# A change to a kernel

A Trainium2 kernel in raw Bass. Each change is traced through the code before it is run; then its result is given, and at the end why.

## The inputs

From the reference program:

~~~python
D_MODEL = 1024
BATCH = 1
SEQ = 1024
DEPTH = 1
DN_HEADS = 4
DN_DK = 128
DN_DV = 128
CONV_K = 4
CHUNK = 64
DSA_HEADS = 8
DSA_DH = 64
Q_RANK = 256
KV_RANK = 128
IDX_HEADS = 8
IDX_DIM = 64
TOPK_MAX = 256
Q_BLOCK = 128
NUM_BUCKETS = 32
MAX_DISTANCE = 128
MEM_LEN = 256
X_HEADS = 4
X_DH = D_MODEL // X_HEADS
D_FF = -(-8 * D_MODEL // (3 * 256)) * 256
EPS = 1e-6
DN_QK_W = DN_HEADS * DN_DK
DN_V_W = DN_HEADS * DN_DV
PROJ_SIZES = (DN_QK_W, DN_QK_W, DN_V_W, DN_V_W, DN_HEADS, DN_HEADS, Q_RANK, KV_RANK, IDX_DIM, IDX_HEADS)
PROJ_OUT = sum(PROJ_SIZES)
MIX_WIDTH = DN_V_W + DSA_HEADS * DSA_DH
DEPTH_2 = 2
D_MIX = D_MODEL
FOX_HEADS = 8
FOX_HEAD_DIM = 64
FOX_W = FOX_HEADS * FOX_HEAD_DIM
MLA_HEADS = 8
MLA_NOPE = 64
MLA_ROPE = 32
MLA_V = 64
MLA_W = MLA_HEADS * MLA_V
Q_LORA = 256
KV_LORA = 128
ROPE_THETA = 10000.0
IN_SIZES = (FOX_W, FOX_W, FOX_W, FOX_HEADS, FOX_W,
            Q_LORA, KV_LORA, MLA_ROPE, MLA_W)
_drawn_inputs = setup_inputs
def setup_inputs(seed=0):
    out = dict(first_inputs(seed))
    for name, value in second_inputs(seed + 1).items():
        if name != "x":
            out[name + "_2"] = value
    return out
def setup_inputs(seed=0):
    import zlib
    import numpy as np
    out = dict(_drawn_inputs(seed))
    spreads = {}
    factors = {'dn_norm_g': 6.552,
     'q_norm_g': 4.763,
     'kv_norm_g': 8.0,
     'kidx_ln_g': 4.658,
     'kidx_ln_b': 5.944,
     'g_xattn': 8.0,
     'g_mem': 8.0,
     'g_ffn': 4.178,
     'g_final': 3.095,
     'norm_g_2': 8.0,
     'b_ada_2': 5.47,
     'q_norm_g_2': 8.0,
     'w_uq_2': 2.744,
     'kv_norm_g_2': 8.0,
     'final_g_2': 2.782}
    for name, (base, spread) in spreads.items():
        noise = np.random.default_rng([zlib.crc32(name.encode()), seed]).standard_normal(out[name].shape)
        drawn = base * np.exp(spread * noise) if base else spread * noise
        out[name] = __import__('jax').numpy.asarray(drawn.astype(out[name].dtype))
    for name, factor in factors.items():
        out[name] = (out[name] * factor).astype(out[name].dtype)
    return out
~~~

## The kernel

This version passes the check below. Parts that the changes do not touch are left out, as marked.

~~~python
from contextlib import ExitStack, contextmanager
import numpy as np
import concourse.bass as bass
from concourse import mybir
F32 = mybir.dt.float32
F32R = mybir.dt.float32r
I32 = mybir.dt.int32
BF16 = mybir.dt.bfloat16
ALU = mybir.AluOpType
ACT = mybir.ActivationFunctionType
AX_X = mybir.AxisListType.X
ds = bass.ds
P = 128
BANK = 512
SEQ = 1024
D = 1024
KD = D // P
NT = SEQ // P
HALVES = SEQ // BANK
EPS = 1e-6
# ... lines 21 to 34 left out
KF = D_FF // P
# ... lines 36 to 59 left out
HANKEL = BAND + P
# ... lines 61 to 91 left out
def wait(eng, sem, value):
    if not isinstance(value, int) or value > 0:
        eng.wait_ge(sem, value)
# ... lines 95 to 105 left out
    def __init__(self, eng, sem):
        self.eng, self.sem, self.n = eng, sem, 0
# ... lines 108 to 111 left out
class Stage:
    def __init__(self, nc, scope):
        self.nc, self.scope, self.sems = nc, scope, []
    def sb(self, name, shape, dt=F32):
        return self.scope.enter_context(self.nc.sbuf_tensor(self.nc.get_next_instruction_name() + name, shape, dt))
    def ps(self, name, shape):
        return self.scope.enter_context(self.nc.psum_tensor(self.nc.get_next_instruction_name() + name, shape, F32))
    def sem(self, name):
        s = self.scope.enter_context(self.nc.semaphore(self.nc.get_next_instruction_name() + name))
        self.sems.append(s)
        return s
    def two(self, name):
        return [self.sem(f"{name}0"), self.sem(f"{name}1")]
# ... lines 125 to 133 left out
        st = Stage(nc, scope)
# ... lines 135 to 139 left out
    def __init__(self, weights):
        self.w = weights
# ... lines 142 to 145 left out
class TilesReady:
    def __init__(self, sem):
        self.sem = sem
# ... lines 149 to 159 stand in the diff
            if self.made:
                self.hi, self.lo = [ahead[0]] + self.hi, [ahead[1]] + self.lo
        else:
            self.raw, self.hi, self.lo = other.raw, other.hi, other.lo
        self.loaded, self.rounded = st.two("w_loaded"), st.two("w_rounded")
        self.ready, self.used = st.two("w_ready"), st.two("w_used")
        self.steps, self.dmas = Slots([1] * len(dmas)), Slots(dmas)
# ... lines 167 to 170 left out
    def load(self, sp, i, b, cols, pieces, kt=None):
# ... lines 172 to 174 left out
        raw = self.view(self.raw[s], kt or self.kt, cols)
        wait(sp, self.ready[s], self.steps.before(i, b))
        for at, n, src in pieces:
            sp.dma_start(raw[:, :, at:at + n], src).then_inc(self.loaded[s], 16)
    def split(self, pool, i, b, cols, kt=None):
# ... lines 180 to 193 left out
    def multiply(self, pe, i, b, cols, out, hi, lo, kt=None, norm=None):
        s, kt, nc = b % 2, kt or self.kt, self.nc
# ... lines 196 to 208 left out
def cols_of(w, col, n):
    return w.rearrange("(k p) n -> p k n", p=P)[:, :, ds(col, n)]
# ... lines 211 to 218 left out
        rows = [st.sb(f"rows{t}", [P, D]) for t in range(tiles)]
# ... lines 220 to 253 left out
    for _ in range(n):
        nc.tensor.matmul(out, stationary, moving, start=True, stop=True)
class InverseRoot:
    STEPS = 5
    def __init__(self, st, nc, const, tiles, scale, slots, groups=1, psum=None):
        self.nc, self.const, self.tiles, self.scale, self.groups, self.slots = nc, const, tiles, scale, groups, slots
        self.var, self.root, self.inv, self.fix = (st.sb(f"{n}_tok", [P, groups * tiles]) for n in ("var", "root", "inv", "fix"))
        self.sums, self.wide = psum or (st.ps("token_sums", [P, groups * tiles])[:, :], [st.ps(f"spread{s}", [P, tiles * P])[:, :] for s in range(self.slots)])
        self.row_sums = None
        self.summed, self.scaled, self.rooted = st.sem("summed"), st.sem("scaled_sums"), st.sem("rooted")
        self.step, self.spread, self.read = st.sem("root_step"), st.sem("spread"), st.sem("spread_read")
    def pe_sum(self, pe, g, squares):
        for t in range(self.tiles):
            at = g * self.tiles + t
            last = self.nc.tensor.matmul(self.sums[:, ds(at, 1)], squares[:, t * P:(t + 1) * P], self.const["c_ones"][:, 0:1], start=True, stop=True)
        last.then_inc(self.summed, 1)
    def act_root(self, act):
        act.wait_ge(self.scaled, 1)
        self.nc.scalar.activation(self.root[:, :], self.var[:, :], ACT.Sqrt).then_inc(self.rooted, 1)
    def dve_invert(self, dve):
        v = self.nc.vector
        if self.row_sums is None:
            dve.wait_ge(self.summed, self.groups)
        v.tensor_scalar(self.var[:, :], self.sums if self.row_sums is None else self.row_sums[:, :], self.scale, EPS, ALU.mult, ALU.add).then_inc(self.scaled, 1)
        self.dve_refine(dve)
# ... lines 279 to 286 left out
    def pe_spread(self, pe, g=0):
# ... lines 288 to 295 left out
    def __init__(self, st, nc, const, src, kt, n, gain, hi=None, lo=None, out=None, shift=None, scratch=None, psum=None, ssq=None, on_dve=False, row_sums=None):
        self.on_dve, self.ident = on_dve, const["c_ident"][:, :]
        self.nc, self.src, self.kt, self.gain, self.hi, self.lo, self.out, self.shift = nc, src, kt, gain, hi, lo, out, shift
        scratch = scratch or [st.sb(f"norm_scratch{s}", [P, n])[:, :] for s in range(4)]
        self.sq, self.ssq, self.normed, self.summed = scratch[0:2], scratch[2], scratch[0:4], ssq is not None or row_sums is not None
        if ssq is not None:
            self.ssq = ssq[:, :]
        self.ir = self.make_root(st, nc, const, n // P, 1.0 / (kt * P), psum and (psum[0], [psum[1]]))
        self.row_sums = self.ir.row_sums = row_sums
        self.squared, self.added = st.two("squared"), st.sem("added")
        self.scaled, self.rounded, self.split = st.sem("scaled"), st.sem("rounded"), st.two("split")
    def make_root(self, st, nc, const, tiles, scale, psum):
        return InverseRoot(st, nc, const, tiles, scale, 1, psum=psum)
    def on_pool(self, k):
        return k % 2 == 0 and self.shift is None and not self.on_dve
    def wait_tile(self, eng, k):
        eng.wait_ge(self.split[k % 2], k // 2 + 1)
# ... lines 313 to 316 left out
    def act_round(self, act, tiles=None):
# ... lines 318 to 324 left out
    def act(self, act):
        self.act_squares(act)
        self.ir.act_root(act)
        self.act_round(act)
    def pe_sum(self, pe):
        if self.row_sums is not None:
            return
        if not self.summed:
            pe.wait_ge(self.added, self.kt)
        self.ir.pe_sum(pe, 0, self.ssq)
    def pe(self, pe, unread):
        self.pe_sum(pe)
        keep_running(self.nc, 2, unread, self.ident, self.src[:, 0, 0:BANK])
        self.ir.pe_spread(pe)
        keep_running(self.nc, 4, unread, self.ident, self.src[:, 0, 0:BANK])
# ... lines 340 to 370 left out
    def dve(self, dve):
        self.dve_add(dve)
        self.ir.dve_invert(dve)
        self.dve_scale(dve)
    def pool(self, pool):
        for k in range(self.kt if self.out is None else 0):
            if self.on_pool(k):
                pool.wait_ge(self.rounded, k + 1)
                self.nc.gpsimd.tensor_tensor(self.lo[:, k, :], self.normed[k % 4], self.hi[:, k, :].bitcast(F32),
                                             ALU.subtract).then_inc(self.split[k % 2], 1)
class NormedTwice(Normed):
    def __init__(self, st, nc, const, src, kt, n, gain, hi, lo, shift, scratch, ssq, first_gain, ssq_gained):
        super().__init__(st, nc, const, src, kt, n, gain, hi=hi, lo=lo, shift=shift, scratch=scratch, ssq=ssq)
        self.const, self.ssq_gained, self.first_gain, self.second_gain = const, ssq_gained, first_gain, gain
        self.gain = st.sb("gains_of_both", [P, kt])
        self.gains_set, self.vars_set, self.first_spread, self.first_done = (st.sem(n) for n in ("gains_set", "vars_set", "first_spread", "first_done"))
    def make_root(self, st, nc, const, tiles, scale, psum):
        return InverseRoot(st, nc, const, tiles, scale, 1, groups=2, psum=psum)
    def pe_sum(self, pe):
        self.ir.pe_sum(pe, 0, self.ssq_gained)
        self.ir.pe_sum(pe, 1, self.ssq)
    def dve(self, dve):
        v, ir, n = self.nc.vector, self.ir, self.ir.tiles
# ... lines 394 to 402 left out
    def pe_first_spread(self, pe):
        n = self.ir.tiles
        pe.wait_ge(self.scaled, self.kt)
        for t in range(n):
            last = self.nc.tensor.matmul(self.ir.wide[0][:, t * P:(t + 1) * P], self.ir.inv[:, n + t:n + t + 1].to_broadcast([P, P]), self.ident, start=True, stop=True)
        last.then_inc(self.first_spread, 1)
    def dve_first(self, dve):
        dve.wait_ge(self.first_spread, 1)
# ... lines 411 to 416 stand in the diff
    return nc.vector.tensor_scalar(out, x, GRID_ROUND, GRID_ROUND, ALU.add, ALU.subtract)
class SquareSums:
    def __init__(self, st, nc, x_T, ssq, sq=None):
        self.nc, self.x_T, self.ssq = nc, x_T, ssq
        self.sq = sq or [st.sb(f"sum_sq{s}", [P, SEQ])[:, :] for s in range(2)]
        self.squared, self.added = st.two("sum_squared"), st.sem("sum_added")
    def act(self, act, i, b):
        wait(act, self.added, 2 * i + b - 1)
        self.nc.scalar.activation(self.sq[b], self.x_T[:, 2 * i + b, :], ACT.Square).then_inc(self.squared[b], 1)
# ... lines 426 to 435 left out
        rows = [st.sb(f"rows{s}", [P, D]) for s in range(2)]
        gain_row = st.sb("gain_row", [P, D])
        tps = [st.ps(f"tps{s}", [P, KD, P]) for s in range(2)]
        ir = InverseRoot(st, nc, const, NT, 1.0 / D, 0)
        gain_in, turned, scaled, stored = st.sem("gain_in"), st.two("turned"), st.two("scaled"), st.two("stored")
# ... lines 441 to 472 left out
class MemoryNorm:
    def __init__(self, st, nc, const, src, gain, hi, lo, rows):
        self.nc, self.const, self.src = nc, const, src
        self.rows = rows
        self.m_T = st.sb("m_T", [P, KD, MEM])
        self.tps, sums, wide = st.ps("m_tps", [P, KD, P]), st.ps("m_sums", [P, BANK]), st.ps("m_wide", [P, BANK])
        self.sums = sums
        self.row_in, self.turned, self.copied = st.two("m_row_in"), st.sem("m_turned"), st.sem("m_copied")
        self.norm = Normed(st, nc, const, src=self.m_T, kt=KD, n=MEM, gain=gain, hi=hi, lo=lo, psum=(sums[:, 0:MEM // P], wide[:, 0:MEM]), on_dve=True)
# ... lines 482 to 506 left out
    def dve(self, dve, j):
        if j == 2:
            self.norm.dve_add(dve)
        elif j == 4:
# ... lines 511 to 519 stand in the diff
        squares = SquareSums(st, nc, x_T, ssq)
        with nc.Block() as block:
            @block.sync
            def _(sp):
                for j in range(KD):
                    sw.load(sp, j // 2, j % 2, P, [(0, P, cols_of(w, j * P, P))])
# ... lines 526 to 537 stand in the diff
                    nc.scalar.activation(hi[:, k, :], y_T[:, k, :], ACT.Copy).then_inc(rounded, 1)
                for j in range(KD):
# ... lines 540 to 566 left out
class BlockAhead:
    def __init__(self, st, nc, const, w, ahead):
        self.nc, self.ones, self.w, (self.hi, self.lo) = nc, const["c_ones"], w, ahead
        self.raw = st.sb("ahead_raw", [P, KD * P])
        self.loaded, self.rounded = st.sem("ahead_loaded"), st.sem("ahead_rounded")
    def sp(self, sp):
        sp.dma_start(self.raw[:, :].rearrange("p (k n) -> p k n", k=KD), cols_of(self.w, 0, P)).then_inc(self.loaded, 16)
    def pool(self, pool):
        pool.wait_ge(self.loaded, 16)
        PIECE = 2 * P
        for n in range(KD * P // PIECE):
            part = slice(n * PIECE, (n + 1) * PIECE)
# ... lines 579 to 601 stand in the diff
        g_squared, g_added = st.two("g_squared"), st.sem("g_added")
        ada = Modulation(st, nc, dram, mods, [y_T[:, s, :] for s in range(Modulation.SLOTS)], y_T[:, 5, :])
        def added_before(i, n, h):
            return i * KD + HALVES * (n // 2 - 1) + h + 1
        def load(sp, i, s):
            f = 2 * i + s
            sw.load(sp, f, 0, P, [(0, P, cols_of(w_gate, f * P, P))])
            sw.load(sp, f, 1, P, [(0, P, cols_of(w_up, f * P, P))])
            wait(sp, d_ready[s], i)
# ... lines 611 to 630 stand in the diff
            f = 2 * i + s
            wait(pe, product, HALVES * f)
            sw.multiply(pe, f, 1, P, [p_u[:, h, :] for h in range(HALVES)], halves_of(hi), halves_of(lo))
# ... lines 634 to 638 left out
        def down_mm(pe, i):
# ... lines 640 to 646 left out
            for h in range(HALVES):
                pe.wait_ge(a_ready, HALVES * (2 * i + 1) + h + 1)
                for n in range(2):
                    down_part(n, h, 1, False, True).then_inc(down[n], 1)
            for n in range(2, KD):
                for h in range(HALVES):
# ... lines 653 to 655 left out
                    if (n, h) != (KD - 1, HALVES - 1):
# ... lines 657 to 666 stand in the diff
            for h in range(HALVES):
# ... lines 668 to 676 stand in the diff
                cols = slice(h * BANK, (h + 1) * BANK)
                nc.vector.tensor_tensor(act_f[:, cols], act_g[:, cols], p_u[:, h, :], ALU.mult).then_inc(product, 1)
            for h in range(HALVES):
                cols = slice(h * BANK, (h + 1) * BANK)
                dve.wait_ge(a_rounded, HALVES * f + h + 1)
                nc.vector.tensor_tensor(a_lo[s][:, cols], act_f[:, cols], a_hi[s][:, cols].bitcast(F32), ALU.subtract).then_inc(a_ready, 1)
        def add(dve, i):
# ... lines 684 to 692 left out
            for n, h in [(0, 0), (1, 0), (0, 1), (1, 1)] + [(n, h) for n in range(2, KD) for h in range(HALVES)]:
# ... lines 694 to 698 left out
                nc.vector.tensor_tensor(x_n, x_n, p_d[n % 2][:, h, :], ALU.add).then_inc(d_added[n % 2], 1)
# ... lines 700 to 703 left out
        with nc.Block() as block:
            @block.sync
# ... lines 706 to 712 stand in the diff
                load(sp, 1, 0)
                ada.sp(sp, 1)
                with sp.Fori(1, n_pairs - 1) as i:
# ... lines 716 to 722 left out
            def _(pool):
# ... lines 724 to 729 stand in the diff
                        nc.gpsimd.tensor_tensor(ssq_gained, gained[0], const["c_ones"][:, 0:1].to_broadcast([P, SEQ]), ALU.mult).then_inc(g_added, 1)
                    else:
                        pool.wait_ge(g_added, n)
# ... lines 733 to 740 stand in the diff
                    up_mm(pe, i, 1)
                    if not isinstance(i, int) or i < n_pairs - 1:
                        gate_mm(pe, i + 1, 0)
                    down_mm(pe, i)
                keep_running(nc, 20, p_u[:, 0, :], hi[:, 0, 0:P], hi[:, 0, 0:BANK])
            @block.scalar
# ... lines 747 to 752 stand in the diff
                    round_product(act, i, 0)
# ... lines 754 to 760 left out
                for n in range(KD):
                    act.wait_ge(d_added[n % 2], (n_pairs - 1) * KD + HALVES * (n // 2) + HALVES)
                    squares.act(act, n // 2, n % 2)
                    wait(act, g_added, n - 1)
                    nc.scalar.activation(gained[n % 2], x_T[:, n, :], ACT.Square, scale=next_gain[:, n:n + 1]).then_inc(g_squared[n % 2], 1)
# ... lines 766 to 778 stand in the diff
                    if first:
                        rope.dve_table(dve)
class Rope:
    PARTS, N = P // ROPE, SEQ * ROPE // P
    def __init__(self, st, nc, dram, turns_T, spare):
        self.nc, self.dram, self.turns_T = nc, dram, turns_T
        self.pos, self.ang, self.sin = (spare[:, n * self.N:(n + 1) * self.N] for n in range(3))
        self.freq, self.sign = st.sb("rope_freq", [P, 1]), st.sb("rope_sign", [P, 1])
        self.table_in, self.step, self.sines, self.stored = (st.sem(f"rope_{n}") for n in ("in", "step", "sines", "stored"))
# ... lines 788 to 818 left out
    def act(self, act):
        act.wait_ge(self.step, 8)
        self.nc.scalar.activation(self.sin, self.ang, ACT.Sin).then_inc(self.sines, 1)
        self.nc.scalar.activation(self.pos, self.ang, ACT.Sin, scale=0.5).then_inc(self.sines, 1)
    def sp_store(self, sp):
        sp.wait_ge(self.step, 11)
        for at, table in ((0, self.pos), (ROPE, self.sin), (2 * ROPE, self.pos), (3 * ROPE, self.sin)):
# ... lines 826 to 833 left out
        self.nc, self.dram, self.raw, self.c_row = nc, dram, raw, c_row
        self.mod, self.norm_gain, self.gain = mods
        self.w = dram["w_ada_2"].rearrange("l n k -> (l n) k")
        self.sums, self.part = st.sb("ada_sums", [P, LAYERS, self.TILES]), st.sb("ada_part", [P, self.SLOTS])
        self.bias = st.sb("ada_bias", [P, LAYERS, self.TILES])
        self.small_in, self.acted, self.gathered, self.biased = (st.sem(f"ada_{n}") for n in ("small_in", "acted", "gathered", "biased"))
        self.loaded, self.summed = ([st.sem(f"ada_{n}{s}") for s in range(self.SLOTS)] for n in ("loaded", "summed"))
# ... lines 841 to 844 left out
    def act(self, act):
        act.dma_start(self.c_row, self.dram["c_2"][0].partition_broadcast(P)).then_inc(self.small_in, 16)
        for layer in range(LAYERS):
            act.dma_start(self.bias[:, layer, :], self.dram["b_ada_2"][layer]).then_inc(self.small_in, 16)
            act.dma_start(self.norm_gain[:, layer, :], self.dram["norm_g_2"][layer]).then_inc(self.small_in, 16)
# ... lines 850 to 872 left out
    def __init__(self, st, nc, const, heads, widths, dv, probs, probs_T, mask=None, sparse=None, grid=None, order=None, turned=False):
        self.nc, self.const, self.widths, self.dv, self.mask, self.sparse = nc, const, widths, dv, mask, sparse
        self.nt = len(widths)
        self.tiles = order or list(range(self.nt))
# ... lines 877 to 881 left out
        self.probs, self.probs_T = probs, probs_T
        self.neg_max, self.sums, self.inv = st.sb("neg_max", [P, 4]), st.sb("sums", [P, 4]), st.sb("inv", [P, 4])
# ... lines 884 to 1050 left out
    def pool(self, pool, i):
        for u in range(self.n):
            s, head, t, w = self.unit(u)
            pool.wait_ge(self.on_grid[s], self.steps.after(i, u))
            self.nc.gpsimd.tensor_tensor(self.probs[u % self.depth][:, 0:w], self.probs[u % self.depth][:, 0:w], self.grid[u % self.depth][:, 0:w], ALU.subtract).then_inc(self.rest[s], 1)
# ... lines 1056 to 1184 left out
    def __init__(self, st, nc, b_f, const, scratch, acc, used):
        self.nc, self.const, self.b_f, self.scratch, self.acc, self.used = nc, const, b_f, scratch, acc, used
        self.z, self.t, self.m, self.cum = (st.sb(n, [H8, SEQ]) for n in ("z", "t", "m", "cum"))
        self.bias = st.sb("bias", [H8, 1])
        self.bias_in, self.softplus, self.running, self.stored = st.sem("bias_in"), st.sem("softplus"), st.sem("running"), st.sem("stored")
    def load(self, sp):
        sp.dma_start(self.bias[:, :], self.b_f).then_inc(self.bias_in, 16)
# ... lines 1192 to 1203 left out
    def dve(self, dve):
        own, v, m, cum = Own(dve, self.running), self.nc.vector, self.m, self.cum
        dve.wait_ge(self.softplus, 4)
        own(v.tensor_scalar(m[:, :], self.z[:, :], 0.0, None, ALU.min))
        own(v.tensor_tensor(m[:, :], m[:, :], self.t[:, :], ALU.subtract))
        own(v.tensor_tensor_scan(cum[:, :], self.const["c_ones"][0:H8, 0:1].to_broadcast([H8, SEQ]), m[:, :], 0.0, ALU.mult, ALU.add))
# ... lines 1210 to 1713 left out
def latents_stage(nc, const, dram, norms, misc_T, key_T, head_w, db_da, bias_rows, qw):
    with stage(nc) as st:
# ... lines 1716 to 1731 left out
        with nc.Block() as block:
# ... lines 1733 to 1800 left out
            def _(act):
# ... lines 1802 to 1807 left out
                for n in norms:
                    n.act_round(act)
                act.wait_ge(small_in, 32)
                act.wait_ge(returned, 1)
# ... lines 1812 to 1818 stand in the diff
    ON_ACT = [1, 3, 5]
    ON_DVE = [r for r in range(NS) if r not in ON_ACT]
    parts = [(t, at, min((t + 1) * P - at, BANK)) for t in tiles for at in range(0, (t + 1) * P, BANK)]
    units = [(n, t, at, w) for n in range(PAIRS) for t, at, w in parts]
    BITS = 31
# ... lines 1824 to 1830 stand in the diff
        count, negative, sign, slope, base, level, signs, ties, left = (small(n) for n in (
# ... lines 1832 to 1850 left out
        with nc.Block() as block:
# ... lines 1852 to 1927 left out
            def _(dve):
# ... lines 1929 to 1999 left out
                for r, t in enumerate(tiles):
# ... lines 2001 to 2006 left out
                    own(v.tensor_tensor_scan(running[:, 0:w], const["c_ones"][:, 0:1].to_broadcast([P, w]), junk[r % 2][:, 0:w], 0.0, ALU.mult, ALU.add))
# ... lines 2008 to 2014 stand in the diff
    with stage(nc) as st:
        two = lambda n, shape, dt=F32: [st.sb(f"{n}{s}", shape, dt) for s in range(2)]
        w_raw, w_hi, w_lo = st.sb("w_raw", [P, KQ, P]), st.sb("w_hi", [P, KQ, P], F32R), st.sb("w_lo", [P, KQ, P], F32R)
        w_uk, w_uv = two("w_uk", [P, P]), two("w_uv", [P, 2, DH])
        flip, flip_r = st.sb("flip", [P, P]), st.sb("flip_r", [P, P], F32R)
        band = two("band", [P, H8, BAND])
        q_abs = [two(f"q_abs{s}", [P, SEQ]) for s in range(2)]
# ... lines 2022 to 2028 stand in the diff
        PT = [st.ps(f"PT{s}", [P, BANK]) for s in range(2)]
        O, aux = st.ps("O", [P, GROUP, P]), st.ps("aux", [P, BANK])
        small_in, w_in, latent_in, band_in = st.sem("small_in"), st.sem("w_in"), st.two("latent_in"), st.sem("band_in")
# ... lines 2032 to 2880 left out
    def act(self, act, i, b):
        wait(act, self.added, 2 * i + b - 1)
        self.nc.scalar.activation(self.sq[b], self.x_T[:, (2 * i + b + KD // 2) % KD, :], ACT.Square).then_inc(self.squared[b], 1)
def delta_project_stage(nc, const, dram, w, o_T, gates, y_T, hi_T, lo_T, x_T, ssq, saved, memory):
    HALF = KD // 2
    with stage(nc) as st:
# ... lines 2887 to 2898 left out
        with nc.Block() as block:
# ... lines 2900 to 2964 left out
            def _(dve):
# ... lines 2966 to 2983 left out
                for p in range(KD):
                    if p % HALF == 0:
                        dve.wait_ge(x_back[p // HALF], 16)
                    dve.wait_ge(sw.used[p % 2], p // 2 + 1)
                    x_n, sums = x_T[:, column(p), :], acc[p % 2][:, :, :].rearrange("p h n -> p (h n)")
                    v.tensor_tensor(x_n, x_n, sums, ALU.add).then_inc(added[p % 2], 1)
                    if p > 0:
# ... lines 2991 to 2997 stand in the diff
    STEPS = SEQ // WIDE
    UNITS = X_HEADS * STEPS
    BLOCKS, PIECES = 6, 8
    ALL = BLOCKS * X_HEADS
    K0, K1, V0, V1, Q0, Q1, Q0_REST, Q1_REST = range(PIECES)
    with stage(nc) as st:
        two = lambda n, shape, dt=F32: [st.sb(f"{n}{s}", shape, dt) for s in range(2)]
# ... lines 3005 to 3011 stand in the diff
        norm = Normed(st, nc, const, hi=hi, lo=lo, psum=(VT[:, 0:NT], S[:, :, :].rearrange("p h n -> p (h n)")), on_dve=True, **norm)
        w_in, w_rounded, w_ready = st.two("w_in"), st.sem("w_rounded"), st.sem("w_ready")
# ... lines 3014 to 3016 left out
        product, inverted, probs_ready = st.sem("product"), st.sem("inverted"), st.sem("probs_ready")
# ... lines 3018 to 3031 left out
        with nc.Block() as block:
# ... lines 3033 to 3192 left out
            def _(dve):
# ... lines 3194 to 3206 left out
                def divide(u):
# ... lines 3208 to 3212 left out
                    dve.wait_ge(product, 2 * (u + 1))
                    v.reciprocal(inv[:, o, :], sums[:, o, :]).then_inc(inverted, 1)
# ... lines 3215 to 3217 left out
                norm.dve(dve)
# ... lines 3219 to 3231 stand in the diff
        bias_rows = nc.dram_tensor("bias_rows", (2, H8, HANKEL), F32, kind="Internal").ap()
        w = dram["w_in"][0]
        gates = sb("dn_gates", [P, DN_HEADS, SEQ])
        head_w, db_da = sb("head_w", [P, NT, H8]), sb("db_da", [P, NT, 2 * DN_HEADS])
# ... lines 3236 to 3244 left out
        with nc.sbuf_tensor("h_hi", [P, KD, SEQ], F32R) as hi, nc.sbuf_tensor("h_lo", [P, KD, SEQ], F32R) as lo:
# ... lines 3246 to 3251 left out
            ], save=(saved, x_T[:, :, :]), norm=dict(src=x_T, kt=KD, n=SEQ, gain=gains["g_mix"], row_sums=row_sums,
                                                     scratch=[y_T[:, s, :] for s in range(4)] + [v_T[:, 0, :]]))
            late = ExitStack()
            qw = v_T[:, 2, :].rearrange("p (k n) -> p k n", k=KQ), late.enter_context(nc.sbuf_tensor("qw_hi", [P, KQ, PAIRS * P], F32R))[:, :, :]
            latents_stage(nc, const, dram, [
# ... lines 3257 to 3287 stand in the diff
        saved = nc.dram_tensor("saved_x2", (P, KD, SEQ), F32, kind="Internal").ap()
        for layer in range(LAYERS):
            w = dram["w_in_2"][layer]
            mod, gain, lat_gain = mods[0][:, layer, :], mods[2][:, layer, :], lat_gains[:, layer, :]
            first = dict(first_gain=gains["g_final"], ssq_gained=ssq_gained) if layer == 0 else None
            with nc.sbuf_tensor(f"h2_hi{layer}", [P, KD, SEQ], F32R) as h2_hi:
                lat_hi, lat_lo, ahead = h2_hi[:, 0:KQ + 1, :], h2_hi[:, KQ + 1:2 * (KQ + 1), :], (h2_hi[:, KD - 2, :], h2_hi[:, KD - 1, :])
                with nc.sbuf_tensor(f"lat{layer}", [P, KQ + 3, SEQ], F32) as lat:
                    norm = dict(src=x_T, kt=KD, n=SEQ, gain=gain, shift=mod, scratch=[lat[:, s, :] for s in range(KQ + 3)], ssq=ssq)
                    with nc.sbuf_tensor(f"h2_lo{layer}", [P, KD, SEQ], F32R) as lo, nc.sbuf_tensor(f"v_hi{layer}", [P, KD, P], F32R) as v_hi, \
                            nc.sbuf_tensor(f"v_lo{layer}", [P, KD, P], F32R) as v_lo:
# ... lines 3299 to 3305 left out
def build(nc, dram, out):
    with ExitStack() as ctx:
# ... lines 3308 to 3311 left out
        gains = {n: sb(n, list(dram[n].shape)) for n in names}
        lat_gains = sb("lat_gains", [P, LAYERS, KQ + 1])
        layer_gains = [(lat_gains[:, layer, at:end], dram[n][layer]) for layer in range(LAYERS) for n, at, end in (("q_norm_g_2", 0, KQ), ("kv_norm_g_2", KQ, KQ + 1))]
        row_sums = sb("row_sums", [P, NT])
# ... lines 3316 to 3324 stand in the diff
    return np.ascontiguousarray(a.reshape(-1, P).T)
# ... lines 3326 to 3345 left out
~~~

## The check

Each version is built for the chip and then run in the instruction-level simulator with its race detector on. The run must end, and the outputs must be finite and agree with the reference within bounds. A version can fail by a data race, a semaphore race, a deadlock, NaN or inf, wrong values, a read of memory that it has not written, or a refusal by the build. The simulator fills memory that was never written with NaN and refuses most reads of bytes that still belong to an earlier tile.

## Change 1, to the kernel above

~~~diff
--- before.py
+++ after.py
@@ -149,11 +149,11 @@
     def wait_tile(self, eng, k):
         eng.wait_ge(self.sem, k + 1)
 class SplitWeights:
-    def __init__(self, st, nc, kt, dmas, ones, other=None, width=P, ahead=None):
+    def __init__(self, st, nc, kt, dmas, ones, other=None, width=P, ahead=None, lent=None):
         self.nc, self.kt, self.ones, self.made = nc, kt, ones, ahead is not None
         self.mark = st.sb("w_mark", [P, 2]) if self.made else None
         if other is None:
-            self.raw = [st.sb(f"w_raw{s}", [P, kt * width]) for s in range(2)]
+            self.raw = ([] if lent is None else [lent]) + [st.sb(f"w_raw{s}", [P, kt * width]) for s in range(0 if lent is None else 1, 2)]
             first = 1 if self.made else 0
             self.hi = [st.sb(f"w_hi{s}", [P, kt * width], F32R) for s in range(first, 2)]
             self.lo = [st.sb(f"w_lo{s}", [P, kt * width], F32R) for s in range(first, 2)]
@@ -411,6 +411,32 @@
         for k in range(self.kt):
             x = self.src[:, k, :]
             self.nc.vector.scalar_tensor_tensor(out=x, in0=x, scalar=self.first_gain[:, k:k + 1], in1=self.ir.wide[0], op0=ALU.mult, op1=ALU.mult).then_inc(self.first_done, 1)
+class SplitWithGain:
+    def __init__(self, st, nc, const, src, kt, n, gain, hi, lo, psum, ssq, root):
+        self.nc, self.src, self.kt, self.gain, self.hi, self.lo, self.ssq, self.root = nc, src, kt, gain, hi, lo, ssq, root
+        self.ir = InverseRoot(st, nc, const, n // P, 1.0 / (kt * P), 1, psum=(psum[0], [psum[1]]))
+        self.rounded, self.split, self.root_out = st.sem("gained_rounded"), st.sem("gained_split"), st.sem("root_out")
+    def wait_tile(self, eng, k):
+        eng.wait_ge(self.split, k + 1)
+    def act_round(self, act, tiles):
+        for k in tiles:
+            self.nc.scalar.activation(self.hi[:, k, :], self.src[:, k, :], ACT.Copy, scale=self.gain[:, k:k + 1]).then_inc(self.rounded, 1)
+    def act(self, act):
+        self.act_round(act, range(3))
+        self.ir.act_root(act)
+        self.act_round(act, range(3, self.kt))
+    def act_keep_root(self, act):
+        act.wait_ge(self.ir.spread, 1)
+        self.nc.scalar.activation(self.root, self.ir.wide[0], ACT.Copy).then_inc(self.root_out, 1)
+    def dve_rest(self, dve, tiles):
+        for k in tiles:
+            dve.wait_ge(self.rounded, k + 1)
+            self.nc.vector.scalar_tensor_tensor(out=self.lo[:, k, :], in0=self.src[:, k, :], scalar=self.gain[:, k:k + 1], in1=self.hi[:, k, :].bitcast(F32),
+                                                op0=ALU.mult, op1=ALU.subtract).then_inc(self.split, 1)
+    def dve(self, dve):
+        self.dve_rest(dve, range(4))
+        self.ir.dve_invert(dve)
+        self.dve_rest(dve, range(4, self.kt))
 GRID = 0.25
 GRID_ROUND = 1.5 * 2.0 ** 23 * GRID
 def to_grid(nc, out, x):
@@ -511,9 +537,10 @@
             self.norm.ir.dve_invert(dve)
         elif j == 6:
             self.norm.dve_scale(dve)
-def project_stage(nc, const, w, y_T, hi, lo, x_T, ssq, gate=None, saved=None, ahead=None):
+def project_stage(nc, const, w, y_T, hi, lo, x_T, ssq, gate=None, saved=None, ahead=None, following=None):
     with stage(nc) as st:
         sw = SplitWeights(st, nc, KD, [1, 1], const["c_ones"], ahead=ahead)
+        next_rounded = st.sem("next_rounded")
         acc = [st.ps(f"acc{s}", [P, HALVES, BANK]) for s in range(2)]
         rounded, added, x_back = st.sem("y_rounded"), st.two("added"), st.sem("x_back")
         y_split = TilesReady(st.sem("y_split"))
@@ -526,12 +553,21 @@
                     if j == 1:
                         if saved is not None:
                             sp.dma_start(x_T[:, :, :], saved).then_inc(x_back, 16)
+                if following is not None:
+                    sw.load(sp, KD // 2, 0, P, [(0, P, cols_of(following[0], 0, P))])
             @block.gpsimd
             def _(pool):
                 for j in range(KD):
                     if j == 1 and ahead is not None:
                         pool.wait_ge(y_split.sem, KD - 2)
                     sw.split(pool, j // 2, j % 2, P)
+                if following is not None:
+                    _, next_hi, next_lo = following
+                    pool.wait_ge(sw.loaded[0], 16 * (KD // 2 + (0 if sw.made else 1)))
+                    pool.wait_ge(y_split.sem, KD)
+                    nc.gpsimd.tensor_tensor(next_hi, sw.raw[0][:, :], const["c_ones"][:, 0:1].to_broadcast([P, KD * P]), ALU.mult).then_inc(next_rounded, 1)
+                    pool.wait_ge(next_rounded, 1)
+                    nc.gpsimd.tensor_tensor(next_lo, sw.raw[0][:, :], next_hi.bitcast(F32), ALU.subtract)
             @block.scalar
             def _(act):
                 for k in range(KD):
@@ -579,23 +615,24 @@
             self.nc.gpsimd.tensor_tensor(self.hi[:, part], self.raw[:, part], self.ones[:, 0:1].to_broadcast([P, PIECE]), ALU.mult).then_inc(self.rounded, 1)
             pool.wait_ge(self.rounded, n + 1)
             self.nc.gpsimd.tensor_tensor(self.lo[:, part], self.raw[:, part], self.hi[:, part].bitcast(F32), ALU.subtract)
-def ffn_stage(nc, const, w_gate, w_up, w_down, hi, lo, x_T, norm, dram, mods, y_T, turns_T, next_gain, ssq, ssq_gained):
+def ffn_stage(nc, const, w_gate, w_up, w_down, hi, lo, x_T, gain, dram, mods, y_T, turns_T, next_gain, ssq, ssq_gained, ahead, down_tiles, products):
     with stage(nc) as st:
-        sw = SplitWeights(st, nc, KD, [1, 1], const["c_ones"])
+        sw = SplitWeights(st, nc, KD, [1, 1], const["c_ones"], ahead=ahead)
         d_raw = [st.sb(f"d_raw{s}", [P, D]) for s in range(2)]
-        d_hi = [st.sb(f"d_hi{s}", [P, D], F32R) for s in range(2)]
-        d_lo = [st.sb(f"d_lo{s}", [P, D], F32R) for s in range(2)]
+        d_hi = [down_tiles[0], st.sb("d_hi1", [P, D], F32R)]
+        d_lo = [down_tiles[1], st.sb("d_lo1", [P, D], F32R)]
         act_g, act_f = st.sb("act_g", [P, SEQ]), st.sb("act_f", [P, SEQ])
-        a_hi = [st.sb(f"a_hi{s}", [P, SEQ], F32R) for s in range(2)]
-        a_lo = [st.sb(f"a_lo{s}", [P, SEQ], F32R) for s in range(2)]
+        a_hi, a_lo = products[0:2], products[2:4]
         p_g, p_u = st.ps("p_g", [P, HALVES, BANK]), st.ps("p_u", [P, HALVES, BANK])
         p_d = [st.ps(f"p_d{s}", [P, HALVES, BANK]) for s in range(2)]
         d_loaded, d_rounded, d_ready = st.two("d_loaded"), st.two("d_rounded"), st.two("d_ready")
         gated, product, a_rounded, a_ready = st.sem("gated"), st.sem("product"), st.sem("a_rounded"), st.sem("a_ready")
+        g_scaled, g_rooted = st.sem("g_scaled"), st.sem("g_rooted")
         down, d_added, d_used = st.two("down"), st.two("d_added"), st.sem("d_used")
         flat = lambda t: t[:, :, :].rearrange("p h n -> p (h n)")
         n_pairs = KF // 2
-        norm = Normed(st, nc, const, hi=hi, lo=lo, psum=(p_d[0][:, 0, 0:NT], flat(p_d[1])), **norm)
+        root = ssq_gained
+        norm = SplitWithGain(st, nc, const, x_T, KD, SEQ, gain, hi, lo, (p_d[0][:, 0, 0:NT], flat(p_d[1])), ssq, root)
         rope = Rope(st, nc, dram, turns_T, y_T[:, 4, :])
         squares = SquareSums(st, nc, x_T, ssq, [y_T[:, s, :] for s in (0, 1)])
         gained = [y_T[:, s, :] for s in (2, 3)]
@@ -611,20 +648,23 @@
             sp.dma_start(d_raw[s][:, :], w_down[ds(f * P, P), :]).then_inc(d_loaded[s], 16)
         def split(pool, i, s):
             f = 2 * i + s
-            if isinstance(f, int) and f == 0:
-                pool.wait_ge(norm.ir.step, norm.ir.STEPS)
             sw.split(pool, f, 0, P)
             if isinstance(f, int) and f == 0:
-                norm.pool(pool)
+                pool.wait_ge(norm.split, KD)
+            else:
+                root_gate(pool, f - 1)
             sw.split(pool, f, 1, P)
             pool.wait_ge(d_loaded[s], 16 * (i + 1))
             wait(pool, d_used, i)
             nc.gpsimd.tensor_tensor(d_hi[s][:, :], d_raw[s][:, :], const["c_ones"][:, 0:1].to_broadcast([P, D]), ALU.mult).then_inc(d_rounded[s], 1)
             pool.wait_ge(d_rounded[s], i + 1)
             nc.gpsimd.tensor_tensor(d_lo[s][:, :], d_raw[s][:, :], d_hi[s][:, :].bitcast(F32), ALU.subtract).then_inc(d_ready[s], 1)
+        def root_gate(pool, f):
+            pool.wait_ge(gated, f + 1)
+            nc.gpsimd.tensor_tensor(act_g[:, :], act_g[:, :], root, ALU.mult).then_inc(g_rooted, 1)
         def gate_mm(pe, i, s):
             f = 2 * i + s
-            wait(pe, gated, f)
+            wait(pe, g_scaled, f)
             sw.multiply(pe, f, 0, P, [p_g[:, h, :] for h in range(HALVES)], halves_of(hi), halves_of(lo),
                         norm=norm if isinstance(f, int) and f == 0 else None)
         def up_mm(pe, i, s):
@@ -657,10 +697,8 @@
                         last.then_inc(down[n % 2], 1)
             last.then_inc(d_used, 1)
         def silu(act, i, s):
-            f = 2 * i + s
-            act.wait_ge(sw.used[0], f + 1)
-            wait(act, product, HALVES * f)
-            nc.scalar.activation(act_g[:, :], flat(p_g), ACT.Silu).then_inc(gated, 1)
+            act.wait_ge(g_scaled, 2 * i + s + 1)
+            nc.scalar.activation(act_g[:, :], act_g[:, :], ACT.Silu).then_inc(gated, 1)
         def round_product(act, i, s):
             f = 2 * i + s
             wait(act, d_used, i)
@@ -668,9 +706,14 @@
                 cols = slice(h * BANK, (h + 1) * BANK)
                 act.wait_ge(product, HALVES * f + h + 1)
                 nc.scalar.activation(a_hi[s][:, cols], act_f[:, cols], ACT.Copy).then_inc(a_rounded, 1)
+        def scale_gate(dve, i, s):
+            f = 2 * i + s
+            dve.wait_ge(sw.used[0], f + 1)
+            wait(dve, product, HALVES * f)
+            nc.vector.tensor_tensor(act_g[:, :], flat(p_g), root, ALU.mult).then_inc(g_scaled, 1)
         def product_of(dve, i, s):
             f = 2 * i + s
-            dve.wait_ge(gated, f + 1)
+            dve.wait_ge(g_rooted, f + 1)
             dve.wait_ge(sw.used[1], f + 1)
             wait(dve, a_ready, HALVES * f)
             for h in range(HALVES):
@@ -706,7 +749,6 @@
             def _(sp):
                 load(sp, 0, 0)
                 load(sp, 0, 1)
-                sp.wait_ge(norm.ir.spread, 1)
                 rope.sp_load(sp)
                 sp.wait_ge(sw.used[0], 1)
                 ada.sp(sp, 0)
@@ -724,6 +766,7 @@
                 for i in both_ends(pool, n_pairs):
                     for s in range(2):
                         split(pool, i, s)
+                root_gate(pool, KF - 1)
                 for n in range(KD // 2):
                     pool.wait_ge(g_squared[n % 2], n // 2 + 1)
                     if n == 0:
@@ -733,8 +776,9 @@
                         nc.gpsimd.tensor_tensor(ssq_gained, ssq_gained, gained[n % 2], ALU.add).then_inc(g_added, 1)
             @block.tensor
             def _(pe):
-                norm.pe(pe, p_u[:, 0, :])
+                norm.ir.pe_sum(pe, 0, ssq)
                 gate_mm(pe, 0, 0)
+                norm.ir.pe_spread(pe)
                 for i in both_ends(pe, n_pairs):
                     up_mm(pe, i, 0)
                     gate_mm(pe, i, 1)
@@ -747,6 +791,7 @@
             def _(act):
                 ada.act(act)
                 norm.act(act)
+                norm.act_keep_root(act)
                 ada.act_row(act)
                 silu(act, 0, 0)
                 for i in both_ends(act, n_pairs):
@@ -766,13 +811,18 @@
             @block.vector
             def _(dve):
                 norm.dve(dve)
+                dve.wait_ge(norm.root_out, 1)
+                scale_gate(dve, 0, 0)
                 for i in both_ends(dve, n_pairs):
                     first = isinstance(i, int) and i == 0
                     product_of(dve, i, 0)
                     if first:
                         ada.dve(dve, 0, range(ada.SLOTS))
                     ada.dve(dve, i + 1, range(ada.SLOTS))
+                    scale_gate(dve, i, 1)
                     product_of(dve, i, 1)
+                    if not isinstance(i, int) or i < n_pairs - 1:
+                        scale_gate(dve, i + 1, 0)
                     if first:
                         rope.dve_angles(dve)
                     add(dve, i)
@@ -1812,7 +1862,7 @@
                 for h in range(2):
                     nc.scalar.activation(key_T[h * IDX_DIM:(h + 1) * IDX_DIM, :], back[0:IDX_DIM, :, :].rearrange("p h n -> p (h n)"),
                                          ACT.Identity, bias=b[:, :], scale=g[:, :])
-def index_stage(nc, const, dram, q_hi, q_lo, key_T, head_w, mask, masks, hi, lo, y_T, v_T, gates, spare, qw):
+def index_stage(nc, const, dram, q_hi, q_lo, key_T, head_w, mask, masks, hi, lo, y_T, v_T, gates, spare, qw, lent):
     tiles = range(SELECT_FROM, NT)
     width = [(t + 1) * P for t in tiles]
     NS = len(tiles)
@@ -1824,7 +1874,7 @@
     with stage(nc) as st:
         blocks = [(C_DQ, y_T[:, DN_HEADS:, :], ACT.Copy), (C_DK, y_T[:, 0:DN_HEADS, :], ACT.Copy), (C_DV, v_T, ACT.Copy), (C_DZ, gates, ACT.Silu)]
         NB = DN_HEADS * len(blocks)
-        dw = SplitWeights(st, nc, KD, [1] * len(blocks), const["c_ones"])
+        dw = SplitWeights(st, nc, KD, [1] * len(blocks), const["c_ones"], lent=lent)
         qw = [*qw, dw.lo[1][:, 0:KQ * PAIRS * P].rearrange("p (k n) -> p k n", k=KQ)]
         small = lambda n, dt=F32: st.sb(n, [P, NS], dt)
         cand = small("cand", I32)
@@ -2008,7 +2058,7 @@
                     v.scalar_tensor_tensor(out=scores(t), in0=running[:, 0:w], scalar=left[:, one], in1=side, op0=ALU.is_gt, op1=ALU.subtract).then_inc(chosen, 1)
                     dve.wait_ge(chosen, r + 1)
                     own(v.tensor_scalar(masks(t), scores(t), 0.0, -MASKED, ALU.is_gt, ALU.mult))
-def sparse_stage(nc, const, dram, q_hi, q_lo, c_T, c_tok, mask, spare, rows, out, delta_small):
+def sparse_stage(nc, const, dram, q_hi, q_lo, c_T, c_tok, mask, spare, rows, out, delta_small, lent_grid):
     ORDER = [7, 1, 5, 3, 6, 0, 4, 2]
     UNITS = 2 * PAIRS * NT
     GROUP = 4
@@ -2022,7 +2072,7 @@
         qd, lat = spare[:, 0:SEQ], spare[:, SEQ:SEQ + BANK]
         o_tok = st.sb("o_tok", [P, 2 * GROUP, P])
         probs = [st.sb(f"probs{s}", [P, SEQ]) for s in range(3)]
-        grid = [st.sb(f"grid{s}", [P, SEQ]) for s in range(3)]
+        grid = [st.sb(f"grid{s}", [P, SEQ]) for s in range(2)] + [lent_grid]
         probs_T = two("probs_T", [P, NT, P])
         least, neg, sums, inv = (st.sb(n, [P, 4]) for n in ("least", "neg", "sums", "inv"))
         S = [st.ps(f"S{s}", [P, HALVES, BANK]) for s in range(2)]
@@ -2991,7 +3041,7 @@
                         squares.dve(dve, (p - 1) // 2, (p - 1) % 2)
                     side.dve(dve, p)
                 squares.dve(dve, (KD - 1) // 2, (KD - 1) % 2)
-def cross_stage(nc, const, w_q, w_kv, hi, lo, m_hi, m_lo, y_T, norm, next_w, ahead):
+def cross_stage(nc, const, w_q, w_kv, hi, lo, m_hi, m_lo, y_T, norm, next_w, ahead, lent):
     KX = X_DH // P
     NM = MEM // P
     WIDE = 2 * P
@@ -3005,7 +3055,7 @@
         w_raw, w_hi, w_lo = two("w_raw", [P, KD, P]), two("w_hi", [P, KD, P], F32R), two("w_lo", [P, KD, P], F32R)
         k_x, v_x, v_tok = two("k_x", [P, KX, MEM]), st.sb("v_x", [P, KX, MEM]), two("v_tok", [P, NM, X_DH])
         probs, grid = ([st.sb(f"{n}{s}", [P, 2, MEM]) for s in range(3)] for n in ("probs", "grid"))
-        probs_T = two("probs_T", [P, NM, WIDE])
+        probs_T = [lent[:, s * NM * WIDE:(s + 1) * NM * WIDE].rearrange("p (m n) -> p m n", n=WIDE) for s in range(2)]
         top, neg, sums, inv = (st.sb(n, [P, 2, 2]) for n in ("top", "neg", "sums", "inv"))
         acc = [st.ps(f"acc{s}", [P, BANK]) for s in range(2)]
         S, PT, O, VT = st.ps("S", [P, 2, BANK]), st.ps("PT", [P, NM, WIDE]), st.ps("O", [P, KX, WIDE]), st.ps("VT", [P, BANK])
@@ -3219,13 +3269,13 @@
                 for u in range(UNITS):
                     to_grid_of(u)
                     divide(u)
-def first_block(nc, dram, const, gains, x_T, y_T, ssq, row_sums):
+def first_block(nc, dram, const, gains, x_T, y_T, ssq, row_sums, lent, feed_forward):
     with nc.sbuf_tensor("cq_hi", [P, KQ, SEQ], F32R) as q_hi, nc.sbuf_tensor("cq_lo", [P, KQ, SEQ], F32R) as q_lo:
         m_hi, m_lo = (q[:, :, :].rearrange("p c (k n) -> p (c k) n", n=MEM) for q in (q_hi, q_lo))
         memory = (dram["mem"][0], gains["g_mem"], m_hi, m_lo)
-        first_mix(nc, dram, const, gains, x_T, y_T, q_hi, q_lo, row_sums, ssq, memory)
-        first_cross(nc, dram, const, gains, x_T, y_T, m_hi, m_lo, ssq)
-def first_mix(nc, dram, const, gains, x_T, y_T, q_hi, q_lo, row_sums, ssq, memory):
+        first_mix(nc, dram, const, gains, x_T, y_T, q_hi, q_lo, row_sums, ssq, memory, lent)
+        first_cross(nc, dram, const, gains, x_T, y_T, m_hi, m_lo, ssq, lent, lambda *ahead: feed_forward(*ahead, q_hi, q_lo))
+def first_mix(nc, dram, const, gains, x_T, y_T, q_hi, q_lo, row_sums, ssq, memory, lent):
     with ExitStack() as ctx:
         sb = lambda n, s, dt=F32: ctx.enter_context(nc.sbuf_tensor(n, s, dt))
         saved = nc.dram_tensor("saved_x", (P, KD, SEQ), F32, kind="Internal").ap()
@@ -3257,31 +3307,33 @@
                 dict(src=lat[:, 0:KQ, :], kt=KQ, n=SEQ, gain=gains["q_norm_g"], hi=q_hi, lo=q_lo, scratch=[y_T[:, s, :] for s in range(4)] + [v_T[:, 0, :]]),
                 dict(src=lat[:, KQ:KQ + 1, :], kt=1, n=SEQ, gain=gains["kv_norm_g"], out=c_T.unsqueeze(1),
                      scratch=[x_T[:, s, :] for s in range(4)] + [v_T[:, 1, :]])], lat[:, 3, :], key_T, head_w, db_da, bias_rows, qw)
-            index_stage(nc, const, dram, q_hi, q_lo, key_T, head_w, mask, chosen, hi, lo, y_T, v_T, gates, c_spare, qw)
+            index_stage(nc, const, dram, q_hi, q_lo, key_T, head_w, mask, chosen, hi, lo, y_T, v_T, gates, c_spare, qw, lent)
             late.close()
         sparse_T = inner.enter_context(nc.sbuf_tensor("sparse_T", [P, PAIRS, SEQ], F32))
         delta_small = [inner.enter_context(nc.sbuf_tensor(n, shape, F32)) for n, shape in (("taps", [P, CONV_K, 3 * DN_HEADS]), ("a_log", [P, DN_HEADS]), ("dt_bias", [P, DN_HEADS]))]
-        sparse_stage(nc, const, dram, q_hi, q_lo, c_T, c_tok, chosen, flat_x[:, MASK_END:at], bias_rows, sparse_T, delta_small)
+        sparse_stage(nc, const, dram, q_hi, q_lo, c_T, c_tok, chosen, flat_x[:, MASK_END:at], bias_rows, sparse_T, delta_small, lent)
         q_T, k_T = x_T[:, 0:DN_HEADS, :], x_T[:, DN_HEADS:, :]
         delta_inputs_stage(nc, const, (y_T[:, DN_HEADS:, :], y_T[:, 0:DN_HEADS, :], v_T), q_T, k_T, v_T, db_da, beta, decay, delta_small, sparse_T, y_T[:, DN_HEADS:, :])
         delta_stage(nc, const, dram, q_T, k_T, v_T, beta, decay)
         inner.close()
         with nc.sbuf_tensor("y_hi", [P, KD, SEQ], F32R) as hi, nc.sbuf_tensor("y_lo", [P, KD, SEQ], F32R) as lo:
             delta_project_stage(nc, const, dram, dram["w_out"][0], q_T, gates, y_T, hi, lo, x_T, ssq, saved, memory)
-def first_cross(nc, dram, const, gains, x_T, y_T, m_hi, m_lo, ssq):
+def first_cross(nc, dram, const, gains, x_T, y_T, m_hi, m_lo, ssq, lent, feed_forward):
     spare_y = [y_T[:, s, :] for s in range(5)]
     with nc.sbuf_tensor("ahead_hi", [P, KD * P], F32R) as ahead_hi, nc.sbuf_tensor("ahead_lo", [P, KD * P], F32R) as ahead_lo:
         ahead = ahead_hi[:, :], ahead_lo[:, :]
         with nc.sbuf_tensor("hx_hi", [P, KD, SEQ], F32R) as hi, nc.sbuf_tensor("hx_lo", [P, KD, SEQ], F32R) as lo:
             cross_stage(nc, const, dram["w_xq"][0], dram["w_xkv"][0], hi, lo, m_hi, m_lo, y_T,
-                        dict(src=x_T, kt=KD, n=SEQ, gain=gains["g_xattn"], scratch=spare_y, ssq=ssq), dram["w_xo"][0], ahead)
-        with nc.sbuf_tensor("yx_hi", [P, KD, SEQ], F32R) as hi, nc.sbuf_tensor("yx_lo", [P, KD, SEQ], F32R) as lo:
-            project_stage(nc, const, dram["w_xo"][0], y_T, hi, lo, x_T, ssq, ahead=ahead)
-def first_ffn(nc, dram, const, gains, x_T, y_T, mods, turns_T, ssq, ssq_gained):
+                        dict(src=x_T, kt=KD, n=SEQ, gain=gains["g_xattn"], scratch=spare_y, ssq=ssq), dram["w_xo"][0], ahead, lent)
+        with nc.sbuf_tensor("gate_hi", [P, KD * P], F32R) as gate_hi, nc.sbuf_tensor("gate_lo", [P, KD * P], F32R) as gate_lo:
+            gate_ahead = gate_hi[:, :], gate_lo[:, :]
+            with nc.sbuf_tensor("yx_hi", [P, KD, SEQ], F32R) as hi, nc.sbuf_tensor("yx_lo", [P, KD, SEQ], F32R) as lo:
+                project_stage(nc, const, dram["w_xo"][0], y_T, hi, lo, x_T, ssq, ahead=ahead, following=(dram["w_gate"][0], *gate_ahead))
+            feed_forward(gate_ahead, ahead)
+def first_ffn(nc, dram, const, gains, x_T, y_T, mods, turns_T, ssq, ssq_gained, gate_ahead, down, a_hi, a_lo):
     with nc.sbuf_tensor("hf_hi", [P, KD, SEQ], F32R) as hi, nc.sbuf_tensor("hf_lo", [P, KD, SEQ], F32R) as lo:
         ffn_stage(nc, const, dram["w_gate"][0], dram["w_up"][0], dram["w_down"][0], hi, lo, x_T,
-                  dict(src=x_T, kt=KD, n=SEQ, gain=gains["g_ffn"], scratch=[y_T[:, s, :] for s in range(5)], ssq=ssq),
-                  dram, mods, y_T, turns_T, gains["g_final"], ssq, ssq_gained)
+                  gains["g_ffn"], dram, mods, y_T, turns_T, gains["g_final"], ssq, ssq_gained, gate_ahead, down, [t[:, s, :] for t in (a_hi, a_lo) for s in range(2)])
 def second_block(nc, dram, const, gains, x_T, y_T, mods, lat_gains, turns_T, ssq, ssq_gained):
     with ExitStack() as ctx:
         scratch = nc.dram_tensor("forget_rows", (H8, SEQ), F32, kind="Internal").ap()
@@ -3316,9 +3368,9 @@
         load_stage(nc, const, dram["x"][0], NT, x_T, [(t[:, :], dram[n]) for n, t in (const | gains).items()] + layer_gains, row_sums)
         mods = sb("mods", [P, LAYERS, 3 * KD]), sb("norm_gains", [P, LAYERS, KD]), sb("mod_gains", [P, LAYERS, KD])
         ssq, ssq_gained = y_T[:, KD - 1, :], y_T[:, KD - 2, :]
-        first_block(nc, dram, const, gains, x_T, y_T, ssq, row_sums)
         turns_T = sb("turns_T", [P, SEQ])
-        first_ffn(nc, dram, const, gains, x_T, y_T, mods, turns_T, ssq, ssq_gained)
+        first_block(nc, dram, const, gains, x_T, y_T, ssq, row_sums, turns_T,
+                    lambda *tiles: first_ffn(nc, dram, const, gains, x_T, y_T, mods, turns_T, ssq, ssq_gained, *tiles))
         second_block(nc, dram, const, gains, x_T, y_T, mods, lat_gains, turns_T, ssq, ssq_gained)
         final_stage(nc, const, dram["final_g_2"], x_T, ssq, out)
 def columns(a):
~~~

### Trace

Step 1. Hunks in order.
- SplitWeights gains `lent`, which replaces `w_raw0`.
- New class SplitWithGain: semaphores `gained_rounded`, `gained_split`, `root_out`; Act, DVE and PE parts around an InverseRoot.
- project_stage gains `following`: one more load into raw[0] and two Pool operations into `next_hi` and `next_lo`, with `next_rounded`.
- ffn_stage: gate weights ahead, d_hi[0]/d_lo[0] and a_hi/a_lo passed in, Normed replaced by SplitWithGain, `root = ssq_gained`, new `g_scaled` and `g_rooted`, new `scale_gate` on DVE and `root_gate` on Pool; the `norm.ir.step` and `norm.ir.spread` waits go.
- index_stage, sparse_stage and cross_stage take `turns_T` as w_raw0, grid[2] and probs_T.
- first_block and its callees nest the feed-forward inside the scopes of q_hi/q_lo, ahead and gate; build allocates turns_T earlier.

Step 2. Lent shapes. turns_T is [P, SEQ], 1024 columns. As w_raw0 it must be kt*width = 8*128 = 1024. As grid[2] it is [P, SEQ]. In cross, NM = 2 and WIDE = 256, so slice s covers s*512 to s*512+512, and two slices fill 1024. The three stages run one after another, and Rope, which writes turns_T, belongs to the later ffn_stage. The shapes fit. The code that writes these buffers inside each stage is left out.

Step 3. Arguments. `feed_forward(gate_ahead, ahead)` calls the lambda, which appends q_hi and q_lo; first_ffn receives gate_ahead, down, a_hi, a_lo. The products list is hi0, hi1, lo0, lo1, so `products[0:2]` are the hi parts and `products[2:4]` the lo parts. Each is 1024 columns, F32R. The down tiles are [P, 1024], F32R, which is D. Names and sizes agree. The m_hi views of q_hi belong to cross, which has ended by then.

Step 4. project_stage with `following`. Slot 0 is used by j = 0, 2, 4, 6; with weights made ahead, the first load is absent, leaving 3 loads, and the new one is the fourth: 64. Pool waits for `16 * (4 + 0)` = 64. Can the new load overwrite raw[0] too soon? `wait(sp, self.ready[s], self.steps.before(i, b))` with i = 4 asks for the fourth split of slot 0 to be ready. The skip itself stands in left-out lines. Pool then writes next_hi, increments next_rounded, waits for 1 and reads next_hi for the low part. The read-after-write carries its own wait, and gate_hi/gate_lo are separate tensors from yx_hi/yx_lo. No fault shows here.

Step 5. ffn arithmetic. The old stage multiplied x by gain and root before both products. Now hi+lo holds x*gain. `scale_gate` makes act_g = p_g*root, Silu is applied in place, `root_gate` multiplies by root once more, and product_of multiplies by p_u. That gives silu(root*G)*(root*U), the same function. DVE's scale_gate has one PSUM input and one SBUF input, so it is legal; Pool's root_gate touches SBUF only.

Step 6. Is `root` overwritten too early? It is y_T[:, 6, :]. Act writes it in act_keep_root after `ir.spread`, and `dve.wait_ge(norm.root_out, 1)` stands before the first DVE read. Pool's first root_gate waits for gated 1, which follows g_scaled 1. At the end, the write of ssq_gained on Pool waits for g_squared, which needs d_added, hence a_ready, hence product and g_rooted 22 (KF = 2816/128 = 22). Both readers are finished. That one closes.

Step 7. Start of the stage, Act queue: ada.act, then norm.act. `self.act_round(act, range(3))` issues k = 0, 1, 2 and brings `gained_rounded` to 3. Next is `self.ir.act_root(act)`, whose first line is `act.wait_ge(self.scaled, 1)`. Only after it comes `self.act_round(act, range(3, self.kt))`, which would bring the count to 4 and on to 8.

Step 8. Start of the stage, DVE queue: norm.dve. `self.dve_rest(dve, range(4))` waits for rounded k+1:
- k = 0 waits for 1, met.
- k = 1 waits for 2, met.
- k = 2 waits for 3, met.
- k = 3 waits for 4.
The count stands at 3. The only increment of this semaphore is in act_round, and its fourth sits behind act_root's wait.

Step 9. Can ir.scaled reach 1 some other way? It is InverseRoot's own semaphore `scaled_sums`. Its increment is the tensor_scalar in `dve_invert`: `.then_inc(self.scaled, 1)`. SplitWithGain.dve calls dve_invert only after dve_rest(range(4)). SplitWithGain defines no `scaled` of its own, and the object that act_root waits on is this same ir. So Act waits for DVE's dve_invert, DVE waits for Act's round of k = 3, and each wait stands ahead of the needed instruction on its own engine's stream. The Trainium skill's architecture page says that each engine has its own instruction stream and program counter and that they meet only through semaphores; nothing lets Act pass its own wait. The ranges 3 and 4 do not match, and the cycle holds on every schedule.

Step 10. The rest of the stage at that moment. PE has done `norm.ir.pe_sum`, and gate_mm(0, 0) goes through wait_tile k = 0 to 2 and stops at k = 3, which needs split 4. Pool stops at `pool.wait_ge(norm.split, KD)`. SP stops at `sw.used[0]` 1. None of these can free Act or DVE.

Step 11. Remaining places. The removed spread wait stood before rope.sp_load, which writes y_T[:, 4, :]; of the scratch passed to it, Normed used only scratch[0:4], and that scratch is gone. With `2 * i + s` values in loops, the made-ahead counting of SplitWeights rests on left-out lines. No SBUF total can be formed from the printed code; turns_T lives longer, while raw, grid, probs_T and a tiles are removed to compensate.

Step 12. Weighing. The cycle of Steps 7 to 9 is certain once ffn_stage begins, and the stages before it show no earlier fault in the printed lines. A build refusal for space is possible but unsupported. The forecast is a deadlock between Act, at `scaled` ≥ 1, and DVE, at `gained_rounded` ≥ 4.

Verdict before the run: it deadlocks (chance of passing: 2 in 100).

### Result

The version deadlocked.

~~~text
DeadlockException: Deadlock detected!
simulate(): machine quiescent with 59 timeline(s) still parked — deadlock:
  core 0 I-13792: parked on SemWait { wait: SyncWait { sync_type: semaphore, id: 229, ant_name: Some("I-13714w_ready1"), wait_mode: sem_ge_imm, wait_value: Some(1), wait_reg: None }, receive_overhead_ns: 0 }
  core 0 I-13939: parked on SemWait { wait: SyncWait { sync_type: semaphore, id: 133, ant_name: Some("I-13755gained_split"), wait_mode: sem_ge_imm, wait_value: Some(8), wait_reg: None }, receive_overhead_ns: 8 }
  core 0 I-14100: parked on SemWait { wait: SyncWait { sync_type: semaphore, id: 133, ant_name: Some("I-13755gained_split"), wait_mode: sem_ge_imm, wait_value: Some(4), wait_reg: None }, receive_overhead_ns: 29 }
~~~

## Trying a fix

Steps 7 to 9 found this cycle: Act holds the fourth `gained_rounded` behind `scaled`, while DVE needs it before `dve_invert`. The printed waits fit its victims: PE at `gained_split` 4, Pool at 8, SP at `w_ready1` 1. The other 56 timelines are cut. Act must round four tiles first.

~~~diff
--- before.py
+++ after.py
@@ -423,7 +423,7 @@
             self.nc.scalar.activation(self.hi[:, k, :], self.src[:, k, :], ACT.Copy, scale=self.gain[:, k:k + 1]).then_inc(self.rounded, 1)
     def act(self, act):
-        self.act_round(act, range(3))
+        self.act_round(act, range(4))
         self.ir.act_root(act)
-        self.act_round(act, range(3, self.kt))
+        self.act_round(act, range(4, self.kt))
     def act_keep_root(self, act):
         act.wait_ge(self.ir.spread, 1)
~~~

Act now brings `gained_rounded` to 4 before its wait on `scaled`, so DVE finishes its first four rests and reaches `dve_invert`. The second range starts at 4, so the total stays 8 and no tile is rounded twice. No space is added. The remaining risk is a fault hidden later in the stage, in the loop counts of the made-ahead weights or the chain of `g_scaled`, `gated` and `g_rooted`. The printed waits of that chain close. Chance of passing: 86 in 100.

The patched version passed the check.

The pass confirms that the cycle is gone and that no later fault of the stage stops the check; the patched version was not run on a chip. It cures the fault and keeps the change. It gives up only a root issued after three roundings: `ACT.Sqrt` now follows the fourth. "Act must round four tiles first" is too strong: DVE's `self.dve_rest(dve, range(4))` could be cut to `range(3)` instead, with the rest from 3, which was not run.

## Why change 1 failed

The rule is the code's wait order, with the architecture page's statement that each engine has its own instruction stream and meets the others through semaphores. Before the change, `Normed.act` called `act_root` ahead of `act_round`, and `Normed.dve` called `dve_invert` ahead of `dve_scale`, so the root did not wait for a rounding. A chip would hang too.

The trace in hindsight. The forecast was right, by the right cause. Steps 7 to 9 decided it, and they hold. Step 10's stops at split 4 and split 8 match the message.

The 22 of step 6 rests on D_FF = 2816, which is correct from the inputs. One statement is false, in step 10: SP does not get as far as `sp.wait_ge(sw.used[0], 1)`. It stops earlier, in `load(sp, 0, 1)`, where the second load of slot 1 waits for `w_ready1` 1, and Pool's first split of that slot stands behind `pool.wait_ge(norm.split, KD)`. The verdict does not depend on it.

Step 4 (the skipped load), step 2 (writers inside the stages) and the `2 * i + s` counting in step 11 rested on left-out lines; the pass of the patched version with those lines unchanged settles them for the simulator, as it does the space doubt.

To carry over. When a change interleaves chunks of work with a handshake on two engines, compare how many chunks stand on each side of the handshake: before the increment that the producer waits for, the consumer must not need more chunks than the producer has issued ahead of that wait.
